# A change to a kernel

A Trainium2 kernel in Tile for eight cores. Each change is traced through the code before it is run; then its result is given, and at the end why.

## The inputs

From the reference program:

~~~python
D_MODEL = 2048
BATCH = 1
SEQ = 256
DEPTH = 2
CHUNK = 64
N_MIXERS = 2
N_A = (DEPTH + N_MIXERS - 1) // N_MIXERS
N_B = DEPTH // N_MIXERS
A_HEADS = 16
A_HEAD_DIM = D_MODEL // A_HEADS
A_LEFT_CHUNKS = 8
A_PAD = A_LEFT_CHUNKS * CHUNK
A_BAND = (A_LEFT_CHUNKS + 1) * CHUNK
A_REL_CLIP = 128
B_HEADS = 8
B_QK_DIM = D_MODEL // (2 * B_HEADS)
B_V_DIM = 2 * B_QK_DIM
Q_BLOCK = 128
T5_BUCKETS = 32
T5_MAX_DIST = 128
D_FF = 4 * D_MODEL
EPS = 1e-6
NEG_INF = -1e30
kernel_name = "hybrid_chunkband_diffattn_sqrelu_trunk"
_drawn_inputs = setup_float32
def setup_float32(seed: int = 0) -> dict:
    key = jax.random.key(0)
    ks = jax.random.split(key, 12)
    f32 = jnp.float32
    x = jax.random.normal(ks[0], (BATCH, SEQ, D_MODEL), f32)
    norm_g = 1.0 + 0.05 * jax.random.normal(ks[1], (DEPTH, 4, D_MODEL), f32)
    a_w_qkv = jax.random.normal(ks[2], (N_A, D_MODEL, 3 * D_MODEL), f32) * D_MODEL ** -0.5
    a_w_o = jax.random.normal(ks[3], (N_A, D_MODEL, D_MODEL), f32) * D_MODEL ** -0.5
    a_rel_bias = 0.5 * jax.random.normal(ks[4], (N_A, 2 * A_REL_CLIP + 1, A_HEADS), f32)
    b_w_qkv = jax.random.normal(ks[5], (N_B, D_MODEL, 3 * D_MODEL), f32) * D_MODEL ** -0.5
    b_w_o = jax.random.normal(ks[6], (N_B, D_MODEL, D_MODEL), f32) * D_MODEL ** -0.5
    b_lambda = 0.1 * jax.random.normal(ks[7], (N_B, 4, B_QK_DIM), f32)
    b_subln_g = 1.0 + 0.05 * jax.random.normal(ks[8], (N_B, B_V_DIM), f32)
    t5_bias = 0.5 * jax.random.normal(ks[9], (T5_BUCKETS, B_HEADS), f32)
    w_up = jax.random.normal(ks[10], (DEPTH, D_MODEL, D_FF), f32) * D_MODEL ** -0.5
    w_down = jax.random.normal(ks[11], (DEPTH, D_FF, D_MODEL), f32) * D_FF ** -0.5
    return {"x": x, "norm_g": norm_g, "a_w_qkv": a_w_qkv, "a_w_o": a_w_o,
            "a_rel_bias": a_rel_bias, "b_w_qkv": b_w_qkv, "b_w_o": b_w_o,
            "b_lambda": b_lambda, "b_subln_g": b_subln_g, "t5_bias": t5_bias,
            "w_up": w_up, "w_down": w_down}
def setup_float32(seed=0):
    import zlib
    import numpy as np
    out = dict(_drawn_inputs(seed))
    spreads = {}
    factors = {}
    for name, (base, spread) in spreads.items():
        noise = np.random.default_rng([zlib.crc32(name.encode()), seed]).standard_normal(out[name].shape)
        drawn = base * np.exp(spread * noise) if base else spread * noise
        out[name] = jnp.asarray(drawn.astype(out[name].dtype))
    for name, factor in factors.items():
        out[name] = (out[name] * factor).astype(out[name].dtype)
    return out
def setup_inputs():
    return {k: jnp.asarray(v).astype(jnp.bfloat16) for k, v in setup_float32(0).items()}
~~~

## The kernel

This version passes the check below.

~~~python
import math
import numpy as np
import concourse.bass as bass
from concourse import mybir
from concourse.masks import make_identity
F32 = mybir.dt.float32
BF = mybir.dt.bfloat16
ALU = mybir.AluOpType
ACT = mybir.ActivationFunctionType
AX = mybir.AxisListType
D = 2048
EPS = 1e-6
NEG = -1e30
GROUPS = [list(range(8))]
ALL = ("core_a", "core_b", "hbm")
T5_RUNS = [(0, 165, 15), (165, 192, 14), (192, 210, 13), (210, 224, 12), (224, 233, 11),
           (233, 240, 10), (240, 244, 9), (244, 248, 8), (248, 249, 7), (249, 250, 6),
           (250, 251, 5), (251, 252, 4), (252, 253, 3), (253, 254, 2), (254, 255, 1),
           (255, 256, 0), (256, 257, 17), (257, 258, 18), (258, 259, 19), (259, 260, 20),
           (260, 261, 21), (261, 262, 22), (262, 263, 23), (263, 267, 24), (267, 271, 25),
           (271, 278, 26), (278, 287, 27), (287, 301, 28), (301, 319, 29), (319, 346, 30),
           (346, 383, 31)]
def input_shard_spec():
    return {
        "a_w_o": (None, ALL, None),
        "b_w_o": (None, ALL, None),
        "a_rel_bias": (None, None, ALL),
        "t5_bias": (None, ALL),
        "w_up": (None, None, ALL),
        "w_down": (None, ALL, None),
    }
def kernel(tc, ins, outs):
    nc = tc.nc
    from contextlib import ExitStack
    with ExitStack() as es:
        _body(tc, nc, ins, outs, es)
def _body(tc, nc, ins, outs, es):
    out = outs[0]
    const = es.enter_context(tc.sbuf_pool(name="const", bufs=1))
    wpool = es.enter_context(tc.sbuf_pool(name="wts", bufs=1))
    work = es.enter_context(tc.sbuf_pool(name="work", bufs=2))
    dram = es.enter_context(tc.tile_pool(name="dram", bufs=1, space=bass.MemoryType.DRAM))
    psb = es.enter_context(tc.psum_pool(name="psb", bufs=4))
    psa = es.enter_context(tc.psum_pool(name="psa", bufs=3))
    psn = es.enter_context(tc.psum_pool(name="psn", bufs=1))
    nc.scalar.preload_act_table_set("natural_log_exp_and_others")
    xs = [work.tile([128, D], BF, tag="po", name=f"x_{h}") for h in range(2)]
    nc.sync.dma_start(out=xs[0][:, 0:1024], in_=ins["x"][0, 0:128, 0:1024])
    g_raw = const.tile([128, 128], BF, name="g_raw")
    nc.scalar.dma_start(out=g_raw[:], in_=ins["norm_g"].rearrange("l i (c p) -> (l i c) p", p=128))
    nc.scalar.dma_start(out=xs[0][:, 1024:2048], in_=ins["x"][0, 0:128, 1024:2048])
    rb = const.tile([1, 257, 2], BF, name="rb")
    nc.scalar.dma_start(out=rb[:], in_=ins["a_rel_bias"][:, :, :])
    pid = nc.sync.partition_id()
    inflight = []
    moved = [0]
    T_LOAD = 11.5
    def wload(dst, src, depth):
        i = nc.sync.dma_start(out=dst, in_=src)
        if len(inflight) >= depth:
            tc.add_manual_dep(i.ins, inflight[-depth].ins.name,
                              mybir.DependencyInfo(mybir.DependencyClass.Sync, mybir.DependencyReason.DATA),
                              reason="pace weight loads")
        inflight.append(i)
        moved[0] += 1
    def avail():
        return T_LOAD + 0.82 * moved[0] + 0.9
    wq, wv, wo, wu, wd, at = {}, {}, {}, {}, {}, {}
    x16 = []
    def load_attn(layer, depth):
        nm = "a" if layer == 0 else "b"
        src = ins[f"{nm}_w_qkv"][0].rearrange("(c p) (j n) -> p c j n", p=128, j=3)
        wq[layer], wv[layer] = [], []
        for i in range(4):
            t = wpool.tile([128, 4, 2, 256], BF, tag="wq", bufs=8, name=f"wq{layer}_{i}")
            for j in range(2):
                wload(t[:, :, j, :], src[:, 4 * i:4 * i + 4, j, bass.ds(pid * 256, 256)], depth)
            wq[layer].append(t)
            at["q", layer, i] = avail()
            if (layer, i) == (0, 2):
                nc.sync.dma_start(out=xs[1][:], in_=ins["x"][0, 128:256, :])
                moved[0] += 2
        for i in range(4):
            t = wpool.tile([128, 4, 256], BF, tag="wv", bufs=8, name=f"wv{layer}_{i}")
            wload(t[:], src[:, 4 * i:4 * i + 4, 2, bass.ds(pid * 256, 256)], depth)
            wv[layer].append(t)
            at["v", layer, i] = avail()
        for h in range(2 if layer == 0 else 0):
            t = work.tile([128, 256], BF, tag="x16", bufs=2, name=f"x16_{h}")
            nc.sync.dma_start(out=t[:], in_=ins["x"][0, bass.ds(pid * 16 + 128 * h, 16), :].rearrange(
                "t (b f) -> (t b) f", b=8))
            x16.append(t)
        t = wpool.tile([128, 2, D], BF, tag="wo", bufs=2, name=f"wo{layer}")
        for n in range(2):
            for k in range(2):
                wload(t[:, k, n * 1024:(n + 1) * 1024],
                      ins[f"{nm}_w_o"][0, k * 128:(k + 1) * 128, n * 1024:(n + 1) * 1024], depth)
        wo[layer] = t
        at["o", layer] = avail()
    def load_up(layer, i, depth):
        src = ins["w_up"][layer].rearrange("(c p) n -> p c n", p=128)
        t = wpool.tile([128, 16, 256], BF, tag="wm", bufs=8, name=f"wu{layer}_{i}")
        for j in range(4):
            wload(t[:, 4 * j:4 * j + 4, :], src[:, 4 * j:4 * j + 4, i * 256:(i + 1) * 256], depth)
        wu[layer, i] = t
        at["u", layer, i] = avail()
    def load_down(layer, i, depth):
        src = ins["w_down"][layer].rearrange("(k p) n -> p k n", p=128)
        t = wpool.tile([128, 8, 512], BF, tag="wm", bufs=8, name=f"wd{layer}_{i}")
        for j in range(4):
            wload(t[:, 2 * j:2 * j + 2, :], src[:, 2 * j:2 * j + 2, i * 512:(i + 1) * 512], depth)
        wd[layer, i] = t
        at["d", layer, i] = avail()
    load_attn(0, 5)
    idb = const.tile([128, 128], BF, name="idb")
    make_identity(nc, idb[:])
    flip = const.tile([128, 128], BF, name="flip")
    nc.gpsimd.memset(flip[:], 0.0)
    nc.gpsimd.affine_select(out=flip[:], in_=flip[:], compare_op=ALU.not_equal, fill=1.0,
                            base=-127, pattern=[[1, 128]], channel_multiplier=1)
    ones = const.tile([128, 128], BF, name="ones")
    nc.vector.memset(ones[:], 1.0 / D)
    onec = const.tile([128, 1], BF, name="onec")
    nc.vector.memset(onec[:], 1.0 / 256)
    one128 = const.tile([128, 128], F32, name="one128")
    nc.vector.memset(one128[:], 1.0)
    def gb(l, i):
        return gT[:, 4 * l + i, :].unsqueeze(2).broadcast_to([128, 16, 16])
    def bt(r):
        return r[:].unsqueeze(1).broadcast_to([128, 16, 16])
    epsc = const.tile([128, 1], F32, name="epsc")
    nc.vector.memset(epsc[:], EPS)
    def rsqrt(r, st):
        nc.scalar.activation(r, st, ACT.Ln, bias=epsc[:])
        nc.scalar.activation(r, r, ACT.Exp, scale=-0.5)
    sel8 = const.tile([128, 8, 128], BF, name="sel8")
    nc.vector.memset(sel8[:], 0.0)
    wz = const.tile([128, 512], BF, name="wz")
    nc.vector.memset(wz[:], 0.0)
    def keep_warm(n):
        for k in range(n):
            pw = psb.tile([128, 512], F32, tag="b", name="pw")
            nc.tensor.matmul(pw[:], lhsT=wz[:, 0:128], rhs=wz[:], start=True, stop=True)
    keep_warm(5)
    gp = psn.tile([128, 128], BF, tag="n", name="gp")
    nc.tensor.transpose(gp[:], g_raw[:], idb[:])
    gT = const.tile([128, 8, 16], F32, name="gT")
    nc.vector.tensor_copy(gT[:].rearrange("p a c -> p (a c)"), gp[:])
    def behind(i, j):
        tc.add_manual_dep(i.ins, j.ins.name,
                          mybir.DependencyInfo(mybir.DependencyClass.NoSync, mybir.DependencyReason.DATA),
                          reason="order")
    order = {}
    def first_norm(h):
        x = xs[h]
        yield (0.0, 0.0, 0, 9.5 + 9.0 * h)
        ya = [work.tile([128, 8, 128], BF, tag="ag", bufs=6, name="y0") for _ in range(2)]
        ss = work.tile([128, 2], F32, tag="ss", name="ss")
        for q in range(4):
            yield (0.26, 0.0, 0, 11.4 + 8.8 * h + 0.6 * (q // 2))
            pt = psb.tile([128, 4, 128], BF, tag="b", name="px")
            for k in range(4):
                c = 4 * q + k
                nc.tensor.transpose(pt[:, k, :], x[:, c * 128:(c + 1) * 128], idb[:])
            s = slice(4 * (q % 2), 4 * (q % 2) + 4)
            if q != 1:
                order["y0", h] = nc.vector.tensor_tensor(
                    out=ya[q // 2][:, s, :], in0=pt[:],
                    in1=gT[:, 0, 4 * q:4 * q + 4].unsqueeze(2).broadcast_to([128, 4, 128]), op=ALU.mult)
            else:
                for k in range(4):
                    i = nc.scalar.activation(ya[0][:, 4 + k, :], pt[:, k, :], ACT.Copy, scale=gT[:, 0, 4 + k:5 + k])
        for j in range(2):
            junk = work.tile([128, 1024], BF, tag="xn", bufs=1, name="junk")
            k = nc.scalar.activation(junk[:], x[:, j * 1024:(j + 1) * 1024], ACT.Square, accum_out=ss[:, j:j + 1])
            if j == 0:
                behind(k, i)
        r = work.tile([128, 1], F32, tag="r0", name="r0")
        nc.vector.tensor_tensor(out=r[:], in0=ss[:, 0:1], in1=ss[:, 1:2], op=ALU.add)
        nc.scalar.activation(r[:], r[:], ACT.Ln, bias=epsc[:], scale=1.0 / D)
        nc.scalar.activation(r[:], r[:], ACT.Exp, scale=-0.5)
        dg = work.tile([128, 128], F32, tag="dg", bufs=1, name="dg")
        nc.vector.tensor_scalar(dg[:], idb[:], r[:], None, op0=ALU.mult)
        R = work.tile([128, 8, 16], F32, tag="R", bufs=4, name="R")
        spawn(5 + h, spread(dg, R, h))
        return (lambda c: ya[c // 8][:, c % 8, :]), R
    def spread(dg, R, h):
        yield (0.3, 0.0, 0, 16.5 + 9.5 * h)
        pr = psn.tile([128, 128], F32, tag="n", name="pr")
        nc.tensor.matmul(pr[:], lhsT=one128[:], rhs=dg[:], start=True, stop=True)
        nc.vector.tensor_copy(R[:].rearrange("p r t -> p (r t)"), pr[:])
    res, msq, U = [None] * 2, [None] * 2, [None] * 2
    def residual(h):
        yield (0.13, 0.0, 2.6, 26.0 + 1.5 * h)
        px = psn.tile([128, 2, 16, 8], BF, tag="n", name="px16")
        for e in range(2):
            nc.tensor.transpose(px[:, e].rearrange("p t b -> p (t b)"), x16[h][:, e * 128:(e + 1) * 128], idb[:])
        t = const.tile([128, 16, 16], F32, name=f"res{h}")
        nc.vector.tensor_copy(t[:].rearrange("p (b e) t -> p e t b", e=2), px[:])
        res[h] = t
        sq = work.tile([128, 16, 16], BF, tag="sq", bufs=1, name="sq")
        nc.vector.tensor_tensor(out=sq[:], in0=t[:], in1=t[:], op=ALU.mult)
        yield (0.42, 1.2, 2.6, 0)
        st = psn.tile([128, 16], F32, tag="n", name="st0")
        for c in range(16):
            nc.tensor.matmul(st[:], lhsT=ones[:], rhs=sq[:, c, :], start=(c == 0), stop=(c == 15))
        m = const.tile([128, 3, 16], F32, name=f"msq{h}")
        nc.vector.tensor_copy(m[:, 2, :], st[:])
        msq[h] = m
        set_u(h, 0, 2)
    def set_u(h, l, i):
        u = const.tile([128, 16, 16], F32, name=f"U{h}_{l}_{i}", tag=f"U{h}")
        nc.gpsimd.tensor_tensor(out=u[:], in0=res[h][:], in1=gb(l, i), op=ALU.mult)
        U[h] = u
    def gather(src, r, h):
        dst = [work.tile([128, 8, 8, 16], BF, tag="ag", bufs=6, name="ag") for _ in range(2)]
        R = work.tile([128, 8, 16], F32, tag="R", bufs=4, name="R")
        with tc.collective(replica_groups=GROUPS, shared_outs=[d[:] for d in dst] + [R[:]], sems=3,
                           stream=f"g{h}") as cc:
            n = [cc.remote_dma_broadcast_einops(
                dst[j][:].rearrange("p r c t -> p r (c t)"), src[j][:].rearrange("p c t -> p (c t)"),
                remote_sem=cc.sems[j], repeat="R p f -> S p R f") for j in range(2)]
            n.append(cc.remote_dma_broadcast_einops(R[:], r[:], remote_sem=cc.sems[2], repeat="R p f -> S p R f"))
            for j, d in enumerate(dst + [R]):
                cc.wait_inc(cc.sems[j], n[j], acquire=[d[:]], expected_ns=2000)
        return (lambda c: dst[c // 8][:, :, c % 8, :]), R
    def exchange(po, h):
        dst = [work.tile([128, 1536], BF, tag="rxa", name="rxa"), work.tile([128, 512], BF, tag="rxb", name="rxb")]
        with tc.collective(replica_groups=GROUPS, shared_outs=[d[:] for d in dst], sems=2, stream=f"a{h}") as cc:
            n = [0, 0]
            for lo, hi in ((0, 1024), (1024, 1536), (1536, 2048)):
                j, off = (1, 1536) if lo == 1536 else (0, 0)
                n[j] += cc.remote_dma_broadcast_einops(
                    dst[j][:, lo - off:hi - off], po[:, lo:hi],
                    remote_sem=cc.sems[j], rearrange="R (S t) f -> S (R t) f")
            for j in range(2):
                cc.wait_inc(cc.sems[j], n[j], acquire=[dst[j][:]], expected_ns=2000)
        return dst
    def add_norm(rx, h, l, gi, nxt, after, lat):
        yst = psn.tile([128, 19, 16], F32, tag="n", name="y")
        y, st = yst[:, 0:16, :], yst[:, 16:19, :]
        yg = work.tile([128, 16, 16], F32, tag="yg", name="yg")
        S = work.tile([128, 3, 16, 16], BF, tag="S", name="S")
        V = work.tile([128, 16, 16], F32, tag="V", name="V")
        for j, (a, b) in enumerate(((0, 12), (12, 16))):
            s = slice(a, b)
            shape = [128, b - a, 16]
            yield (0.028 * (b - a), lat if j == 0 else 1.2, 0, 0)
            for c in range(a, b):
                nc.tensor.matmul(y[:, c, :], lhsT=rx[j][:, (c - a) * 128:(c - a + 1) * 128], rhs=sel[:],
                                 start=True, stop=True)
            sq = nc.scalar.activation(S[:, 0, s, :], y[:, s, :], ACT.Square)
            if j == 1 and (l, h, gi) == (0, 0, 1):
                for e in exps:
                    behind(e, sq)
            nc.vector.tensor_tensor(out=yg[:, s, :], in0=y[:, s, :],
                                    in1=gT[:, 4 * l + gi, s].unsqueeze(2).broadcast_to(shape), op=ALU.mult)
            if nxt:
                nc.vector.scalar_tensor_tensor(out=S[:, 1, s, :], in0=res[h][:, s, :], scalar=2.0, in1=yg[:, s, :],
                                               op0=ALU.mult, op1=ALU.mult)
                if j == 0:
                    nc.scalar.activation(S[:, 2, s, :], yg[:, s, :], ACT.Square)
                else:
                    nc.vector.tensor_tensor(out=S[:, 2, s, :], in0=yg[:, s, :], in1=yg[:, s, :], op=ALU.mult)
                nc.vector.tensor_tensor(out=V[:, s, :], in0=yg[:, s, :],
                                        in1=gT[:, 4 * nxt[0] + nxt[1], s].unsqueeze(2).broadcast_to(shape),
                                        op=ALU.mult)
        yield (0.42, 1.2, 0, 0)
        for c in range(16):
            nc.tensor.matmul(st[:, 0:3, :], lhsT=ones[:], rhs=S[:, :, c, :], start=(c == 0), stop=(c == 15))
        r1 = work.tile([128, 2, 16], F32, tag="r1", name="r1")
        nc.scalar.activation(r1[:, 1, :], st[:, 0, :], ACT.Ln, bias=epsc[:])
        nc.scalar.activation(r1[:, 0, :], r1[:, 1, :], ACT.Exp, scale=-0.5)
        r1b = r1[:, 0, :].unsqueeze(1).broadcast_to([128, 16, 16])
        out_y = None
        if nxt:
            nc.scalar.activation(r1[:, 1, :], r1[:, 1, :], ACT.Exp, scale=-1.0)
            m = msq[h]
            yield (0.0, 0.75, 0, 0)
            nc.vector.tensor_tensor(out=V[:], in0=V[:], in1=r1b, op=ALU.mult)
            nc.vector.tensor_tensor(out=m[:, 0:2, :], in0=st[:, 1:3, :], in1=r1[:], op=ALU.mult)
            q = work.tile([128, 16], F32, tag="q", name="q")
            hg = [work.tile([128, 8, 16], BF, tag="hg", bufs=4, name="hg") for _ in range(2)]
            nc.vector.tensor_tensor(out=hg[0][:], in0=V[:, 0:8, :], in1=U[h][:, 0:8, :], op=ALU.add)
            nc.vector.tensor_reduce(out=q[:], in_=m[:].rearrange("p k t -> p t k"), axis=AX.X, op=ALU.add)
            nc.vector.tensor_tensor(out=hg[1][:], in0=V[:, 8:16, :], in1=U[h][:, 8:16, :], op=ALU.add)
            nc.vector.tensor_scalar(m[:, 2, :], q[:], 0.0, None, op0=ALU.max)
            yield (0.0, 1.2, 0, 0)
            r2 = work.tile([128, 16], F32, tag="r2", name="r2")
            rsqrt(r2[:], m[:, 2, :])
            out_y = gather(hg, r2, h)
        def update():
            nc.gpsimd.tensor_tensor(out=yg[:], in0=yg[:], in1=r1b, op=ALU.mult)
            nc.gpsimd.tensor_tensor(out=res[h][:], in0=res[h][:], in1=yg[:], op=ALU.add)
            if after:
                set_u(h, *after)
        return out_y, update
    use = {}
    def used(kind, l, i):
        use[kind, l, i] = use.get((kind, l, i), 0) + 1
        if l == 0 and use[kind, l, i] == 2:
            (load_up if kind == "u" else load_down)(1, i, 3)
    for i in range(4):
        load_up(0, i, 4)
    for i in range(4):
        load_down(0, i, 4)
    load_attn(1, 3)
    kT = [const.tile([128, 2, 256], BF, name=f"kT{l}") for l in range(2)]
    vv = [const.tile([128, 2, 256], BF, name=f"vv{l}") for l in range(2)]
    def qk(y, l, h, lat, update):
        yT, R = y
        pq = psb.tile([128, 4, 128], F32, tag="b", name="pq")
        for c in range(16):
            if c == 8 and l:
                update()
            yield (0.27, lat if c == 0 else 0.3 if c == 8 and l else 0.0, 3, at["q", l, c // 4] if l == 0 else 0)
            for m in range(4):
                nc.tensor.matmul(pq[:, m, :], lhsT=wq[l][c // 4][:, c % 4, m // 2, (m % 2) * 128:(m % 2 + 1) * 128],
                                 rhs=yT(c), start=(c == 0 and m == 0), stop=(c == 15 and m == 3),
                                 skip_group_check=True)
        qT = work.tile([128, 2, 128], BF, tag="qT", name="qT")
        rt = R[:].rearrange("p r t -> p (r t)")
        for m in range(2):
            nc.vector.scalar_tensor_tensor(out=qT[:, m, :], in0=pq[:, m, :], scalar=128 ** -0.5, in1=rt,
                                           op0=ALU.mult, op1=ALU.mult)
            nc.vector.tensor_tensor(out=kT[l][:, m, h * 128:(h + 1) * 128], in0=pq[:, 2 + m, :], in1=rt, op=ALU.mult)
        spawn(7 + 2 * l + h, values(y, l, h))
        return qT
    def values(y, l, h):
        yT, R = y
        pv = psb.tile([128, 2, 128], F32, tag="b", name="pv")
        for c in range(16):
            if c % 2 == 0:
                yield (0.27, 0.0, 2.5, at["v", l, c // 4] if l == 0 else 0)
            for m in range(2):
                nc.tensor.matmul(pv[:, m, :], lhsT=wv[l][c // 4][:, c % 4, m * 128:(m + 1) * 128],
                                 rhs=yT(c), start=(c == 0 and m == 0), stop=(c == 15 and m == 1),
                                 skip_group_check=True)
        vT = work.tile([128, 2, 128], BF, tag="vT", name="vT")
        nc.vector.tensor_tensor(out=vT[:], in0=pv[:],
                                in1=R[:].rearrange("p r t -> p (r t)").unsqueeze(1).broadcast_to([128, 2, 128]),
                                op=ALU.mult)
        yield (0.13, 1.0, 1, 0)
        pt = psa.tile([128, 256], BF, tag="a", name="vt")
        for m in range(2):
            nc.tensor.transpose(pt[:, m * 128:(m + 1) * 128], vT[:, m, :], idb[:])
        nc.scalar.activation(vv[l][:, h, :], pt[:], ACT.Copy)
        if (l, h) == (1, 1):
            keep_warm(2)
    exps = [None] * 2
    def softmax(qT, l, h):
        nk = 128 * (h + 1)
        nm = work.tile([128, 2], F32, tag="nm", name="nm")
        p = work.tile([128, 2, 256], BF, tag="p", name="p")
        sm = work.tile([128, 2], F32, tag="sm", name="sm")
        ri = work.tile([128, 2], F32, tag="ri", name="ri")
        for m in range(2):
            yield (0.15 + 0.1 * h, 0.95 if m == 0 else 0.25, 1, 0)
            ps = psa.tile([128, 256], F32, tag="a", name="ps")
            mm = [(flip[:], tb[:, m if l == 0 else 2, 256 - nk:]), (qT[:, m, :], kT[l][:, m, :nk])]
            for i, (a, b) in enumerate(mm[::-1] if (l, h) == (0, 0) else mm):
                nc.tensor.matmul(ps[:, :nk], lhsT=a, rhs=b, start=(i == 0), stop=(i == 1))
            nc.vector.tensor_reduce(out=nm[:, m:m + 1], in_=ps[:, :nk], axis=AX.X, op=ALU.max, negate=True)
            exps[m] = nc.scalar.activation(p[:, m, :nk], ps[:, :nk], ACT.Exp, bias=nm[:, m:m + 1], accum_out=sm[:, m:m + 1])
        for m in range(2):
            yield (0.0, 0.45 + 0.2 * h, 1, 0)
            nc.vector.reciprocal(ri[:, m:m + 1], sm[:, m:m + 1])
            if l == 0:
                nc.vector.tensor_scalar(p[:, m, :nk], p[:, m, :nk], ri[:, m:m + 1], None, op0=ALU.mult)
        return p, ri, nk
    def attn_a(qT, l, h):
        p, ri, nk = yield from softmax(qT, l, h)
        pT = work.tile([128, 2, 2, 128], BF, tag="pT", name="pT")
        for m in range(2):
            yield (0.07 * (h + 1), 0.15 if m == 0 else 0.4, 1, 0)
            pt = psa.tile([128, 2, 128], BF, tag="a", name="pt")
            for k in range(h + 1):
                nc.tensor.transpose(pt[:, k, :], p[:, m, k * 128:(k + 1) * 128], idb[:])
            if m == 0:
                nc.vector.tensor_copy(pT[:, m, :h + 1, :], pt[:, :h + 1, :])
            else:
                nc.scalar.activation(pT[:, m, :h + 1, :], pt[:, :h + 1, :], ACT.Copy)
        po = psa.tile([128, 2, 128], F32, tag="a", name="po")
        oT = work.tile([128, 2, 128], BF, tag="oT", name="oT")
        yield (0.14 * (h + 1), 0.7, 1, 0, 7 + h)
        for m in range(2):
            for k in range(h + 1):
                nc.tensor.matmul(po[:, m, :], lhsT=vv[l][:, k, m * 128:(m + 1) * 128], rhs=pT[:, m, k, :],
                                 start=(k == 0), stop=(k == h))
        nc.scalar.activation(oT[:], po[:], ACT.Copy)
        return oT, None
    def attn_b(qT, l, h):
        p, ri, nk = yield from softmax(qT, l, h)
        c1 = work.tile([128, 1], F32, tag="c1", name="c1")
        nc.vector.tensor_tensor(out=c1[:], in0=ri[:, 1:2], in1=lamn[:], op=ALU.mult)
        nc.vector.tensor_scalar(p[:, 1, :nk], p[:, 1, :nk], c1[:], None, op0=ALU.mult)
        a = work.tile([128, 256], BF, tag="pa", name="a")
        nc.vector.scalar_tensor_tensor(out=a[:, :nk], in0=p[:, 0, :nk], scalar=ri[:, 0:1], in1=p[:, 1, :nk],
                                       op0=ALU.mult, op1=ALU.add)
        yield (0.07 * (h + 1), 1.5 + 0.15 * h, 1, 0)
        pt = psa.tile([128, 2, 128], BF, tag="a", name="pt")
        for k in range(h + 1):
            nc.tensor.transpose(pt[:, k, :], a[:, k * 128:(k + 1) * 128], idb[:])
        pT = work.tile([128, 2, 128], BF, tag="pT", name="pT")
        nc.vector.tensor_copy(pT[:, :h + 1, :], pt[:, :h + 1, :])
        yield (0.14 * (h + 1), 0.75, 1, 0, 9 + h)
        oT = work.tile([128, 2, 128], BF, tag="oT", name="oT")
        sq = work.tile([128, 2, 128], BF, tag="osq", name="osq")
        for e in range(2):
            po = psa.tile([128, 128], F32, tag="a", name="po")
            for k in range(h + 1):
                nc.tensor.matmul(po[:], lhsT=vv[l][:, k, e * 128:(e + 1) * 128], rhs=pT[:, k, :],
                                 start=(k == 0), stop=(k == h))
            if e == 0:
                nc.vector.tensor_scalar(oT[:, 0, :], po[:], sg[:, 0:1], None, op0=ALU.mult)
                nc.scalar.activation(sq[:, 0, :], po[:], ACT.Square)
            else:
                nc.scalar.activation(oT[:, 1, :], po[:], ACT.Copy, scale=sg[:, 1:2])
                nc.scalar.activation(sq[:, 1, :], po[:], ACT.Square)
        def scale():
            st = psa.tile([128, 1], F32, tag="a", name="ost")
            for e in range(2):
                nc.tensor.matmul(st[:], lhsT=sq[:, e, :], rhs=onec[:], start=(e == 0), stop=(e == 1))
            r = work.tile([128, 1], F32, tag="or", name="or")
            rsqrt(r[:], st[:])
            return r
        return oT, scale
    def rows_out(lhs, w, nk, scale, l, h, lat, prio, nb):
        po = work.tile([128, D], BF, tag="po", name="po_s")
        for n, (lo, hi) in enumerate(((0, 512), (512, 1024), (1024, 1536), (1536, 1792), (1792, 2048))):
            pp = psb.tile([128, hi - lo], F32, tag="b", name="pp")
            nt = lo // 512
            for k in range(nk):
                if k % 2 == 0:
                    yield (0.53 * (hi - lo) / 512, lat if (n, k) == (0, 0) else 0.0, prio, nb(nt))
                nc.tensor.matmul(pp[:], lhsT=lhs(k), rhs=w(k, nt)[:, lo - nt * 512:hi - nt * 512],
                                 start=(k == 0), stop=(k == nk - 1))
            if n == 0 and scale is not None:
                scale = scale()
            if nk == 8 and n != 3:
                used("d", l, nt)
            if n % 2 == 1:
                nc.scalar.activation(po[:, lo:hi], pp[:], ACT.Copy, scale=1.0 if scale is None else scale[:])
            elif scale is None:
                nc.vector.tensor_copy(po[:, lo:hi], pp[:])
            else:
                nc.vector.tensor_scalar(po[:, lo:hi], pp[:], scale[:], None, op0=ALU.mult)
        return exchange(po, h)
    LAT_AG = 2.35
    def up(y, l, h, update):
        yT, R = y
        hT = work.tile([128, 8, 128], BF, tag="hT", name="hT")
        for b in range(4):
            pu = psb.tile([128, 2, 128], F32, tag="b", name="pu")
            for m in range(2):
                for c in range(16):
                    if c % 8 == 0:
                        if (b, m) == (1, 0) and c == 0:
                            update()
                            if l == 1:
                                spawn(11 + h, res_rows(h))
                        yield (0.53, LAT_AG if (b, m, c) == (0, 0, 0) else 0.25 if (b, m, c) == (0, 0, 8) else 0.0, 3, at["u", l, b] if l == 0 else 0)
                    nc.tensor.matmul(pu[:, m, :], lhsT=wu[l, b][:, c, m * 128:(m + 1) * 128],
                                     rhs=yT(c), start=(c == 0), stop=(c == 15))
            used("u", l, b)
            t = work.tile([128, 2, 128], F32, tag="relu", name="relu")
            nc.vector.scalar_tensor_tensor(
                out=t[:], in0=pu[:], scalar=0.0,
                in1=R[:].rearrange("p r t -> p (r t)").unsqueeze(1).broadcast_to([128, 2, 128]),
                op0=ALU.max, op1=ALU.mult)
            nc.scalar.activation(hT[:, 2 * b:2 * b + 2, :], t[:], ACT.Square)
        return hT
    same = const.tile([128, 128], F32, name="same")
    idf = const.tile([128, 128], F32, name="idf")
    g_rows = const.tile([128, 256], BF, name="g_rows")
    def rows_tables():
        yield (0.0, 0.0, 2.6, 88.0)
        flat = sel8[:].rearrange("p b j -> p (b j)")
        nc.vector.tensor_copy(bass.AP(flat.tensor, flat.offset, [list(flat.ap[0]), [129, 8], [8, 16]]),
                              sel[:].unsqueeze(1).broadcast_to([128, 8, 16]))
        nc.vector.tensor_copy(idf[:], idb[:])
        w = const.tile([128, 16], F32, name="same_w")
        nc.vector.tensor_reduce(out=w[:], in_=idb[:].rearrange("p (t b) -> p t b", b=8), axis=AX.X, op=ALU.add)
        nc.vector.tensor_scalar(same[:].rearrange("p (t b) -> p t b", b=8), w[:].unsqueeze(2).broadcast_to([128, 16, 8]),
                                1.0 / D, None, op0=ALU.mult)
        gx = work.tile([128, 2, 16, 8], BF, tag="sq", bufs=1, name="gx")
        nc.vector.tensor_copy(gx[:], gT[:, 7, :].rearrange("p (b e) -> p e b", e=2).unsqueeze(2).broadcast_to(
            [128, 2, 16, 8]))
        yield (0.14, 1.0, 2.6, 0)
        pg = psb.tile([128, 2, 128], BF, tag="b", name="pg")
        for e in range(2):
            nc.tensor.transpose(pg[:, e, :], gx[:, e].rearrange("p t b -> p (t b)"), idb[:])
        nc.vector.tensor_copy(g_rows[:], pg[:].rearrange("p e f -> p (e f)"))
    def res_rows(h):
        rx = work.tile([128, 2, 16, 8], F32, tag="yg", name="resx")
        nc.vector.tensor_copy(rx[:], res[h][:].rearrange("p (b e) t -> p e t b", e=2))
        yield (0.5, 0.6, 2.6, 0)
        pr = psb.tile([128, 2, 128], F32, tag="b", name="prr")
        for e in range(2):
            nc.tensor.transpose(pr[:, e, :], rx[:, e].rearrange("p t b -> p (t b)"), idf[:])
        t = work.tile([128, 256], F32, tag="V", name="res_rows")
        nc.vector.tensor_copy(t[:], pr[:].rearrange("p e f -> p (e f)"))
        res_rows_t[h] = t
    res_rows_t = [None] * 2
    def finish(rx, h, lat):
        y = psn.tile([128, 260], F32, tag="n", name="yf")
        for j, (a, b) in enumerate(((0, 6), (6, 8))):
            yield (0.14 * (b - a), lat if j == 0 else 2.1 - lat / 3, 0, 0)
            for k in range(a, b):
                nc.tensor.matmul(y[:, 0:256], lhsT=sel8[:, k, :], rhs=rx[j][:, (k - a) * 256:(k - a + 1) * 256],
                                 start=(k == 0), stop=(k == 7))
        ss = work.tile([128, 1], F32, tag="ss1", name="ss1")
        junk = work.tile([128, 256], BF, tag="sq", bufs=1, name="junk1")
        nc.scalar.activation(junk[:], y[:, 0:256], ACT.Square, accum_out=ss[:])
        yg = work.tile([128, 256], F32, tag="yg", name="ygf")
        nc.vector.tensor_tensor(out=yg[:], in0=y[:, 0:256], in1=g_rows[:], op=ALU.mult)
        yield (0.1, 1.5 if h == 0 else 0.7, 0, 0)
        nc.tensor.matmul(y[:, 256:257], lhsT=same[:], rhs=ss[:], start=True, stop=True)
        r = work.tile([128, 1], F32, tag="or", name="rf")
        rsqrt(r[:], y[:, 256:257])
        fin = work.tile([128, 256], BF, tag="fin", name="fin")
        nc.vector.scalar_tensor_tensor(out=fin[:], in0=yg[:], scalar=r[:], in1=res_rows_t[h][:], op0=ALU.mult, op1=ALU.add)
        o = work.tile([128, 8, 256], BF, tag="po", name="o")
        parts = [slice(0, 128)] if h == 0 else [slice(0, 64), slice(64, 128)]
        dst = out[0, h * 128:(h + 1) * 128, :].rearrange("(R t) (b f) -> (t b) R f", R=8, b=8)
        with tc.collective(replica_groups=GROUPS, shared_outs=[o[p] for p in parts], sems=len(parts), stream=f"g{h}") as cc:
            n = [cc.remote_dma_broadcast_einops(o[p], fin[p], remote_sem=cc.sems[i], repeat="R p f -> S p R f")
                 for i, p in enumerate(parts)]
            for i, p in enumerate(parts):
                cc.wait_inc(cc.sems[i], n[i], acquire=[o[p]], expected_ns=2000)
        for i, p in enumerate(parts):
            (nc.scalar if i else nc.sync).dma_start(out=dst[p], in_=o[p])
    def half(h):
        yT = yield from first_norm(h)
        update = None
        for l in range(2):
            qT = yield from qk(yT, l, h, LAT_AG if l else 0.8, update)
            oT, r = yield from (attn_a if l == 0 else attn_b)(qT, l, h)
            rx = yield from rows_out(lambda k: oT[:, k, :], lambda k, n: wo[l][:, k, n * 512:(n + 1) * 512],
                                     2, r, l, h, 0.66, 2, lambda n: at["o", l] if l == 0 else 0)
            yT, update = yield from add_norm(rx, h, l, 1, (l, 2), (1, 0) if l == 0 else None, 2.8 + h)
            hT = yield from up(yT, l, h, update)
            rx = yield from rows_out(lambda k: hT[:, k, :], lambda k, n: wd[l, n][:, k, :],
                                     8, None, l, h, 0.0, 3, lambda n: at["d", l, n] if l == 0 else 0)
            if l == 0:
                yT, update = yield from add_norm(rx, h, l, 3, (1, 0), (1, 2), 0.6 + h)
        yield from finish(rx, h, 0.6)
    NE = 384
    hot_np = np.zeros((32, NE), np.float32)
    for a, b, k in T5_RUNS:
        hot_np[k, a:b] = 1.0
    hot_d = nc.inline_tensor(hot_np, name="t5_hot")
    hot = const.tile([32, NE], BF, name="hot")
    nc.gpsimd.dma_start(hot[:], hot_d[:])
    t5 = const.tile([32, 1], BF, name="t5")
    nc.gpsimd.dma_start(out=t5[:], in_=ins["t5_bias"][:, :])
    lam_init = 0.8 - 0.6 * math.exp(-0.3)
    lm = const.tile([1, 4, 128], BF, name="lm")
    nc.gpsimd.dma_start(out=lm[:], in_=ins["b_lambda"][0:1, :, :])
    sg_raw = const.tile([2, 128], BF, name="sg_raw")
    nc.gpsimd.dma_start(out=sg_raw[:], in_=ins["b_subln_g"].rearrange("o (e p) -> (o e) p", p=128))
    ea = work.tile([1, 3, NE], BF, tag="rxa", name="ea")
    nc.vector.memset(ea[:], 0.0)
    def toeplitz(a, b):
        for i in range(a, b):
            e = ea[:, i, :]
            nc.gpsimd.dma_start(out=tb[:, i, :], in_=bass.AP(e.tensor, e.offset, [list(e.ap[0]), [1, 128], [1, 256]]))
        nc.gpsimd.memset(tb[64:128, a:b, 192:256], NEG)
    sel = const.tile([128, 16], BF, name="sel")
    tb = const.tile([128, 3, 256], BF, name="tb")
    lamn = const.tile([128, 1], F32, name="lamn")
    sg = const.tile([128, 2], F32, name="sg")
    def tables():
        yield (0.0, 0, 1, 14.0)
        behind(nc.vector.tensor_copy(ea[:, 0:2, 0:128], rb[:, 0:1, :].rearrange("o j i -> o i j").broadcast_to([1, 2, 128])),
               order["y0", 0])
        nc.vector.tensor_copy(ea[:, 0:2, 128:383], rb[:, 1:256, :].rearrange("o j i -> o i j"))
        toeplitz(0, 2)
        yield (0.3, 0, 1, 17.0)
        pe = psa.tile([1, NE], F32, tag="a", name="pe")
        nc.tensor.matmul(pe[:], lhsT=t5[:], rhs=hot[:], start=True, stop=True)
        nc.vector.tensor_copy(ea[:, 2, :], pe[:])
        toeplitz(2, 3)
        yield (0.0, 0, 1, 27.0)
        selw = const.tile([128, 16], F32, name="selw")
        behind(nc.vector.tensor_reduce(out=selw[:], in_=idb[:].rearrange("p (r t) -> p t r", r=8), axis=AX.X,
                                       op=ALU.add), order["y0", 1])
        nc.vector.tensor_copy(sel[:], selw[:])
        yield (0.0, 0, 1, 58.0)
        lp = const.tile([1, 2, 128], F32, name="lp")
        behind(nc.vector.tensor_tensor(out=lp[:], in0=lm[:, 0::2, :], in1=lm[:, 1::2, :], op=ALU.mult), order["y0", 1])
        ls = const.tile([1, 2], F32, name="ls")
        nc.vector.tensor_reduce(out=ls[:], in_=lp[:], axis=AX.X, op=ALU.add)
        le = const.tile([1, 2], F32, name="le")
        nc.scalar.activation(le[:], ls[:], ACT.Exp)
        lneg = const.tile([1, 1], F32, name="lneg")
        nc.vector.scalar_tensor_tensor(out=lneg[:], in0=le[:, 1:2], scalar=-lam_init, in1=le[:, 0:1],
                                       op0=ALU.add, op1=ALU.subtract)
        yield (0.2, 1.5, 1, 0)
        plam = psa.tile([128, 1], F32, tag="a", name="plam")
        nc.tensor.matmul(plam[:], lhsT=one128[0:1, :], rhs=lneg[:], start=True, stop=True)
        nc.vector.tensor_copy(lamn[:], plam[:])
        yield (0.1, 0, 1, 0)
        psg = psa.tile([128, 2], BF, tag="a", name="psg")
        nc.tensor.transpose(psg[:], sg_raw[:], idb[:2, :2])
        nc.vector.tensor_scalar(sg[:], psg[:], 1.0 - lam_init, None, op0=ALU.mult)
    with tc.manual_schedule(engines={mybir.EngineType.PE}):
        now = 9.5
        live = {0: half(0), 1: half(1), 2: residual(0), 3: residual(1), 4: tables(), 13: rows_tables()}
        head, stage = {}, dict.fromkeys(live, 0)
        def advance(g):
            try:
                cost, lat, prio, nb, *dep = next(live[g])
                stage[g] += g in head and prio != head[g][2]
                head[g] = (max(now + lat, nb), cost, prio, dep)
            except StopIteration:
                del live[g]
        def spawn(g, gen):
            live[g] = gen
            stage[g] = 0
            advance(g)
        for g in list(live):
            advance(g)
        while live:
            free = [g for g in live if not any(d in live for d in head[g][3])]
            wait = min(head[g][0] for g in free) - now
            if wait > 0.5 and now > 30:
                keep_warm(min(8, int(wait * 1.8)))
            now = max(now, now + wait)
            g = min((g for g in free if head[g][0] <= now), key=lambda g: (head[g][2], stage[g], g))
            now += head[g][1]
            advance(g)
~~~

## The check

Each version is built for the chip and then run in the instruction-level simulator with its race detector on. The run must end, and the outputs must be finite and agree with the reference within bounds. A version can fail by a data race, a semaphore race, a deadlock, NaN or inf, wrong values, a read of memory that it has not written, or a refusal by the build. The simulator fills memory that was never written with NaN and refuses most reads of bytes that still belong to an earlier tile. Tile gives a tile its slot at its first write; tiles of one tag take their slots in the order in which the code first writes them, while other ready work may be reordered; a deadlock over slots is found when the kernel is built.

## Change 1, to the kernel above

~~~diff
--- before.py
+++ after.py
@@ -250,7 +250,7 @@
                 nc.tensor.matmul(y[:, c, :], lhsT=rx[j][:, (c - a) * 128:(c - a + 1) * 128], rhs=sel[:],
                                  start=True, stop=True)
             sq = nc.scalar.activation(S[:, 0, s, :], y[:, s, :], ACT.Square)
-            if j == 1 and (l, h, gi) == (0, 0, 1):
+            if j == 1 and (h, gi) == (0, 1):
                 for e in exps:
                     behind(e, sq)
             nc.vector.tensor_tensor(out=yg[:, s, :], in0=y[:, s, :],
~~~

### Trace

1. The diff has one hunk. In `add_norm`, the guard `(l, h, gi) == (0, 0, 1)` becomes `(h, gi) == (0, 1)`. Two more calls `behind(e, sq)` are made, at l=1, h=0, gi=1, j=1. They touch only ordering edges between ScalarE instructions: the two in `exps` and the Square `sq`. No buffer, bank, semaphore, tag, shape or index changes.

2. Direction of the edge. `wload` calls `tc.add_manual_dep(i.ins, inflight[-depth].ins.name, ...)` so that the new load follows an older one. `behind(i, j)` has the same form, so `behind(e, sq)` puts each exp after `sq`. The class is NoSync, so the edge adds no semaphore but constrains the order of the ScalarE stream, which the Trainium skill describes as strict FIFO.

3. What `exps` holds. It is one shared list, overwritten by `exps[m] = nc.scalar.activation(...)` in whichever softmax was traced last. Question: which softmax is that at each call? The generator loop has to be run by its own costs.

4. Layer 0. qk(0,0) is gated by weights: `at["q",0,3]` = 11.5+0.82·10+0.9 = 20.6, so it ends near 21.7. Its softmax runs about 22.6–23.2. `at["o",0]` = 27.2, so `rows_out` runs about 27.2–29.3; add_norm j=0 follows at +2.8, 32.1, and j=1 near 33.7. qk(0,1) fills gaps and ends near 31.5, and its two exps are traced near 32.7 and 33.2. Its transposes come near 34.7. So j=1 falls between half 1's exps and half 1's transposes: the edge is acyclic. This agrees with the starting version passing.

5. Getting to layer 1. Half 0's up starts near 39.7, its down ends near 57.8. Half 1's up waits behind it (equal prio and stage, larger g). Half 0 then passes add_norm (prio 0) and reaches qk(1,0) at prio 3 with stage two higher, ready near 67. The key `(head[g][2], stage[g], g)` therefore keeps half 1's up and down going to about 76.2. qk(1,0) starts then.

6. Half 0 in layer 1. qk is 16·0.27 plus a 0.3 pause plus half 1's add_norm matmuls, ending near 81.7. Softmax m=0 is near 82.7, m=1 near 83.2; reciprocals end near 84.4. The transposes follow at +1.5, 85.9; output matmuls near 86.8; `rows_out` from 87.5 to 89.7. add_norm j=0 at +2.8 is near 92.5, and j=1 near 94.1–94.3.

7. Half 1 in layer 1. Its add_norm gi=3 begins 1.6 after 76.2; through 1.2, 1.2, 0.75, 1.2 and `LAT_AG` 2.35, qk(1,1) is ready near 85.9. About five steps run before half 0's prio 2 `rows_out` takes PE until 89.7. The remaining eleven, the 0.3 pause, `rows_tables` and half 0's j=0 matmuls bring its end near 93.4. Softmax m=0 then comes at +0.95, near 94.4, and m=1 near 95.

8. At the new call, therefore, `exps[1]` is still layer 1, half 0's exp, and very likely `exps[0]` too. Even if m=0 were traced just earlier, `exps[1]` would need about a microsecond of error in this count.

9. Does `sq` depend on that exp? It reads `y`, written by matmuls with `lhsT=rx[j]`. `rx` comes from `exchange(po, h)`, `po` from `oT`, `oT` from `pT`, `pT` from `p`, and `p` from that exp. Independently, PE order is manual trace order, and half 0's transposes of `a` stand before these y matmuls. So exp → transposes → y matmul → `sq`, and the added edge gives `sq` → exp. That is a cycle.

10. Could an early j=1 save it? Only the window between half 1's m=1 exp and half 1's transposes is acyclic. Before it the list names half 0's own exp; after it PE order closes another cycle. Neither side of the window is safe.

11. Remaining places: j=0 and h=1 make no call, and gi=3 is excluded. No memory access changes, so no race or unwritten read is added.

12. Forecast: the layer 1 call orders half 0's exp behind a Square that needs that exp's result. No schedule satisfies it, so the build should find the cycle or the ScalarE queue stand still. The residual doubt is the hand-run timing, about one microsecond of margin.

Verdict before the run: it deadlocks (chance of passing: 10 in 100).

### Result

The version deadlocked.

~~~text
concourse.bass_interp.DeadlockException: Deadlock detected!
Core 0, ins I-1633, InstActivation from kernel.py::364 deadlocked waiting for instruction I-1865, InstActivation from kernel.py::252 to start in instruction I-1633
Core 0, ins I-1642, InstActivation from kernel.py::364 deadlocked waiting for instruction I-1865, InstActivation from kernel.py::252 to start in instruction I-1642
Core 0, ins I-1666, InstReciprocal from kernel.py::367 deadlocked waiting for instruction I-1633, InstActivation from kernel.py::364 to complete in instruction I-1666
Core 0, ins I-1673, InstReciprocal from kernel.py::367 deadlocked waiting for instruction I-1642, InstActivation from kernel.py::364 to complete in instruction I-1673
Core 0, ins I-1675, InstTensorTensor from kernel.py::395 deadlocked waiting for instruction I-1673, InstReciprocal from kernel.py::367 to complete in instruction I-1675
Core 0, ins I-1676, InstTensorScalarPtr from kernel.py::396 deadlocked waiting for instruction I-1675, InstTensorTensor from kernel.py::395 to complete in instruction I-1676
Core 0, ins I-1676, InstTensorScalarPtr from kernel.py::396 deadlocked waiting for instruction I-1642, InstActivation from kernel.py::364 to complete in instruction I-1676
Core 0, ins I-1678, InstTensorScalarPtr from kernel.py::398 deadlocked waiting for instruction I-1666, InstReciprocal from kernel.py::367 to complete in instruction I-1678
Core 0, ins I-1678, InstTensorScalarPtr from kernel.py::398 deadlocked waiting for instruction I-1633, InstActivation from kernel.py::364 to complete in instruction I-1678
Core 0, ins I-1678, InstTensorScalarPtr from concourse/kernels
~~~

## Trying a fix

Steps 8 and 9 found this: I-1633 and I-1642 (line 364) are half 0's layer 1 exps, held for their descendant I-1865 (line 252); the printed list is cut. A repair must key exps by layer, keep half 1's only, and order exps traced after the Square too.

~~~diff
--- before.py
+++ after.py
@@ -252,5 +252,6 @@
             sq = nc.scalar.activation(S[:, 0, s, :], y[:, s, :], ACT.Square)
             if j == 1 and (h, gi) == (0, 1):
-                for e in exps:
+                order["sq", l] = sq
+                for e in exps[l]:
                     behind(e, sq)
             nc.vector.tensor_tensor(out=yg[:, s, :], in0=y[:, s, :],
@@ -348,5 +349,5 @@
         if (l, h) == (1, 1):
             keep_warm(2)
-    exps = [None] * 2
+    exps = [[], []]
     def softmax(qT, l, h):
         nk = 128 * (h + 1)
@@ -362,5 +363,10 @@
                 nc.tensor.matmul(ps[:, :nk], lhsT=a, rhs=b, start=(i == 0), stop=(i == 1))
             nc.vector.tensor_reduce(out=nm[:, m:m + 1], in_=ps[:, :nk], axis=AX.X, op=ALU.max, negate=True)
-            exps[m] = nc.scalar.activation(p[:, m, :nk], ps[:, :nk], ACT.Exp, bias=nm[:, m:m + 1], accum_out=sm[:, m:m + 1])
+            e = nc.scalar.activation(p[:, m, :nk], ps[:, :nk], ACT.Exp, bias=nm[:, m:m + 1], accum_out=sm[:, m:m + 1])
+            if h == 1:
+                if ("sq", l) in order:
+                    behind(e, order["sq", l])
+                else:
+                    exps[l].append(e)
         for m in range(2):
             yield (0.0, 0.45 + 0.2 * h, 1, 0)
~~~

Half 0's exps get no edge. Layer 0 keeps its two edges, since half 1's exps were already in the list there. In layer 1 half 1's exps are likely traced after the Square, so their edges follow program order and close no cycle. The risk is an exp traced before the Square whose transposes also precede the y matmuls; the numbers 1642 and 1865 lie too far apart to suggest it. No memory access changes. Chance of passing: 92 in 100.

The patched version passed the check.

The pass confirms that the patched version orders without a cycle and that half 0's exps were the held ones: had they been half 1's, the patch would have added the same two edges. It was not run on a chip. It cures the fault by dropping the edges on half 0's exps. In layer 1 it orders half 1's exps instead, which change 1 did not order: they are traced after the Square, so `exps[1]` is empty at the call and both edges come from the new lines in `softmax`. They give up the freedom to start before the Square. The "must" above is too strong: the first version, which has no such edge in layer 1, also passes.

## Why change 1 failed

The rule comes from the code: an ordering edge may not make an instruction wait for one that needs its result, through data or through the manual PE order. Before the change, `l == 0` protected these lines by limiting `behind(e, sq)` to a call at which, by the trace's timing, the list `exps` holds half 1's exps, with that half's transposes still to come.

On a chip. The build stops while the instructions are being ordered, so no program exists and nothing reaches a chip.

The trace in hindsight. The forecast was right. Step 9 decided it, with the chain exp, transposes, y matmul, `sq`; step 3 found the shared list. Recounted: 11.5 + 0.82·10 + 0.9 = 20.6, 11.5 + 0.82·18 + 0.9 = 27.16, and 27.2 + 2.12 + 2.8 = 32.1. Steps 4 to 8 are scheduler estimates run by hand, not printed times. The message does not print the half. The patched version's pass settles it: the patch leaves the order of tracing as it was, and step 8's half 0 holds for both exps. The call fell outside step 10's acyclic window.

To carry over. When a guard on a manual ordering edge is widened, establish which instructions a shared list such as `exps` holds at each new call, and check that the instruction placed first does not need the one placed behind it, through data or through a manual engine order.
